# A change to a kernel

A Trainium2 kernel in raw Bass. Each change is traced through the code before it is run; then its result is given, and at the end why.

## The inputs

From the reference program:

~~~python
D_MODEL = 1024
BATCH = 1
SEQ = 256
DEPTH = 1
MEM_LEN = 256
MOBA_HEADS = D_MODEL // 128
MOBA_HEAD_DIM = 64
MOBA_WIDTH = MOBA_HEADS * MOBA_HEAD_DIM
MOBA_BLOCK = 256
MOBA_TOPK = 3
MOBA_Q_CHUNK = 32
GLA_HEADS = 4
GLA_VAL_DIM = (D_MODEL // 2) // GLA_HEADS
GLA_KEY_DIM = GLA_VAL_DIM // 2
GLA_K_WIDTH = GLA_HEADS * GLA_KEY_DIM
GLA_V_WIDTH = GLA_HEADS * GLA_VAL_DIM
GLA_GATE_RANK = 16
GLA_GATE_TEMP = 16.0
GLA_CHUNK = 64
MIX_WIDTH = MOBA_WIDTH + GLA_V_WIDTH
IN_SPLITS = (MOBA_WIDTH, MOBA_WIDTH, MOBA_WIDTH, GLA_K_WIDTH, GLA_K_WIDTH, GLA_V_WIDTH, GLA_V_WIDTH, GLA_GATE_RANK)
IN_WIDTH = 3 * MOBA_WIDTH + 2 * GLA_K_WIDTH + 2 * GLA_V_WIDTH + GLA_GATE_RANK
XATTN_HEADS = 4
XATTN_HEAD_DIM = D_MODEL // XATTN_HEADS
D_FF = 4 * D_MODEL
LN_EPS = 1e-5
RMS_EPS = 1e-6
DEEPNORM_ALPHA = (2.0 * DEPTH) ** 0.25
DEEPNORM_BETA = (8.0 * DEPTH) ** -0.25
kernel_name = "hymba_moba_gla_deepnorm_layer"
_drawn_inputs = setup_inputs
def setup_inputs(seed: int = 0) -> dict:
    key = jax.random.key(seed)
    ks = jax.random.split(key, 32)
    f32 = jnp.float32
    def nrm(k, shape, fan_in, gain=1.0):
        return jax.random.normal(k, shape, f32) * (gain * fan_in ** -0.5)
    L = DEPTH
    b = DEEPNORM_BETA
    in_gains = (1.0, 1.0, b, 1.0, 1.0, b, 1.0, 1.0)
    pieces = [nrm(ks[10 + i], (L, D_MODEL, w), D_MODEL, g) for i, (w, g) in enumerate(zip(IN_SPLITS, in_gains))]
    w_in = jnp.concatenate(pieces, axis=-1)
    xkv = jnp.concatenate([nrm(ks[20], (L, D_MODEL, D_MODEL), D_MODEL), nrm(ks[21], (L, D_MODEL, D_MODEL), D_MODEL, b)], axis=-1)
    return {
        "x": jax.random.normal(ks[0], (BATCH, SEQ, D_MODEL), f32),
        "mem": jax.random.normal(ks[1], (BATCH, MEM_LEN, D_MODEL), f32),
        "w_in": w_in,
        "w_gate_up": nrm(ks[2], (L, GLA_GATE_RANK, GLA_K_WIDTH), GLA_GATE_RANK),
        "b_gate": 0.1 * jax.random.normal(ks[3], (L, GLA_K_WIDTH), f32),
        "gla_norm_g": 1.0 + 0.02 * jax.random.normal(ks[4], (L, GLA_VAL_DIM), f32),
        "w_mix_o": nrm(ks[5], (L, MIX_WIDTH, D_MODEL), MIX_WIDTH, b),
        "ln1_g": 1.0 + 0.02 * jax.random.normal(ks[6], (L, D_MODEL), f32),
        "ln1_b": 0.02 * jax.random.normal(ks[7], (L, D_MODEL), f32),
        "w_xq": nrm(ks[8], (L, D_MODEL, D_MODEL), D_MODEL),
        "w_xkv": xkv,
        "w_xo": nrm(ks[9], (L, D_MODEL, D_MODEL), D_MODEL, b),
        "ln2_g": 1.0 + 0.02 * jax.random.normal(ks[22], (L, D_MODEL), f32),
        "ln2_b": 0.02 * jax.random.normal(ks[23], (L, D_MODEL), f32),
        "w_ff1": nrm(ks[24], (L, D_MODEL, D_FF), D_MODEL, b),
        "w_ff2": nrm(ks[25], (L, D_FF, D_MODEL), D_FF, b),
        "ln3_g": 1.0 + 0.02 * jax.random.normal(ks[26], (L, D_MODEL), f32),
        "ln3_b": 0.02 * jax.random.normal(ks[27], (L, D_MODEL), f32),
    }
def setup_inputs(seed=0):
    import zlib
    import numpy as np
    out = dict(_drawn_inputs(seed))
    spreads = {}
    factors = {'w_gate_up': 2.839,
     'b_gate': 7.089,
     'gla_norm_g': 25.296,
     'ln1_g': 2.716,
     'ln1_b': 2.861,
     'ln2_g': 7.664,
     'ln2_b': 7.863,
     'ln3_g': 7.821,
     'ln3_b': 8.73}
    for name, (base, spread) in spreads.items():
        noise = np.random.default_rng([zlib.crc32(name.encode()), seed]).standard_normal(out[name].shape)
        drawn = base * np.exp(spread * noise) if base else spread * noise
        out[name] = __import__('jax').numpy.asarray(drawn.astype(out[name].dtype))
    for name, factor in factors.items():
        out[name] = (out[name] * factor).astype(out[name].dtype)
    return out
~~~

## The kernel

This version passes the check below. Parts that the changes do not touch are left out, as marked.

~~~python
from contextlib import ExitStack
import numpy as np
import concourse.bass as bass
from concourse import mybir
D = 1024
S = 256
P = 128
HA, DA = 8, 64
HG, DK, DV = 4, 64, 128
CHUNK = 64
RANK = 16
HX, DX = 4, 256
F = 4 * D
GATE_TEMP = 16.0
LN_EPS, RMS_EPS = 1e-5, 1e-6
ALPHA = 2.0 ** 0.25
QA, KA, VA, QG, KG, VG, RG, GL = 0, 512, 1024, 1536, 1792, 2048, 2560, 3072
LEVELS = [64, 32, 16, 8, 4, 2, 1]
SLOPES = [2.0 ** (-8.0 * (h + 1) / HA) for h in range(HA)]
MASKED = -1e36
# ... lines 21 to 26 stand in the diff
    c[:, C_ID:C_ID + P] = np.eye(P)
    q, k = np.arange(P)[:, None], np.arange(S)[None, :]
    c[:, C_DIST:C_DIST + P] = np.where(k[:, :P] <= q, k[:, :P] - q, MASKED)
    c[:, C_DIST + P:C_DIST + 3 * P] = np.where(k <= q + P, k - q - P, MASKED)
    s, t = np.arange(P)[:, None], np.arange(P)[None, :]
    for n, w in enumerate(LEVELS):
        own = (s // (2 * w) == t // (2 * w)) & (s % (2 * w) < w) & (t % (2 * w) >= w)
        c[:, C_MASK + n * P:C_MASK + (n + 1) * P] = own
    return c
CHUNKS = [
    ("w_in", "cols", QG), ("w_in", "cols", QA), ("w_in", "cols", KA), ("w_in", "cols", VA),
    ("w_in", "cols", VG), ("w_in", "cols", RG),
    ("w_xkv", "cols", 0), ("w_xkv", "cols", 512), ("w_xkv", "cols", 1024),
    ("w_mix_o", "rows", 0), ("w_mix_o", "rows", 512),
    ("w_xkv", "cols", 1536),
    ("w_xq", "cols", 0), ("w_xq", "cols", 512),
# ... lines 43 to 83 left out
FILL = {}
# ... lines 85 to 89 left out
FF_BASE = [sum(b == bank for b, _ in FILL.values()) for bank in range(8)]
def build(nc, x, xT, memT, w_in, w_glr, w_gate_up, b_gate, gla_norm_g, w_mix_o, ln1_g, ln1_b, w_xq, w_xkv,
# ... lines 92 to 97 left out
    with ctx:
        def sb(name, shape, dt=f32):
            return ctx.enter_context(nc.sbuf_tensor(name, shape, dt))
        def sem(name):
            return ctx.enter_context(nc.semaphore(name))
        raw = sb("raw", [P, RAW, 2048])
        w_hi = sb("w_hi", [P, 2, 2, 2048], f32r)
        w_lo = sb("w_lo", [P, 2, 2, 2048], f32r)
        actA = sb("actA", [P, 2, 8, S], f32r)
        actA_hi, actA_lo = actA[:, 0], actA[:, 1]
        actB_hi = sb("actB_hi", [P, 8, S], f32r)
        actB_lo = sb("actB_lo", [P, 8, S], f32r)
        X = sb("X", [P, 2, D])
        wglr = sb("wglr", [P, 8, RANK])
        wgu = sb("wgu", [2 * RANK, 256])
        glrT = sb("glrT", [2 * RANK, S])
        bgate = sb("bgate", [P, 2])
        headsel = sb("headsel", [P, 2])
        gnorm = sb("gnorm", [P, DV])
        negmax = sb("negmax", [P, 2 * HA])
        sums = sb("sums", [P, 2 * HA])
        rsums = sb("rsums", [P, 2 * HA])
        diag = sb("diag", [P, 8])
        ssq = sb("ssq", [P, 8])
        meansq = sb("meansq", [P, 8])
        rms = sb("rms", [P, 8])
        minus_half = sb("minus_half", [P, 8])
        stats = sb("stats", [P, 3, 2, 2, 6])
        mv = sb("mv", [P, 3, 2, 2])
        vareps = sb("vareps", [P, 3, 2, 1])
        rstd = sb("rstd", [P, 3, 2, 1])
        cmax = sb("cmax", [P, 2 * HX])
# ... lines 130 to 135 stand in the diff
            probsT = first.enter_context(nc.sbuf_tensor("probsT", [P, HA * 384], f32))
            qk = first.enter_context(nc.sbuf_tensor("qk", [P, 2048], f32))
            values = first.enter_context(nc.sbuf_tensor("values", [P, 2048], f32))
            gla = first.enter_context(nc.sbuf_tensor("gla", [P, 2560], f32))
            att = first.enter_context(nc.sbuf_tensor("att", [P, 1536], f32))
            reset = first.enter_context(nc.sbuf_tensor("reset", [P, 512], f32))
            qkdiag = first.enter_context(nc.sbuf_tensor("qkdiag", [P, 512], f32))
        again = sb("again", [P, N_CONST + 2 * HA * 384 + 2048 + 2048 + 2560 + 1536 + 512 + 512], f32r)
# ... lines 144 to 166 left out
        lng = probs[:, 2048:3072]
        memv = probsT[:, 0:2048].rearrange("p (t n) -> p t n", t=2)
        lnb = probsT[:, 2048:3072]
# ... lines 170 to 175 left out
        mem_lo_pieces = [shared("probs", 512 * h, 512 * h + 512) for h in range(HX)] \
            + [shared("probsT", m * D + c * 512, m * D + (c + 1) * 512) for c in range(2) for m in range(2)]
# ... lines 178 to 186 left out
        bank = [ctx.enter_context(nc.psum_tensor(f"bank{b}", [P, 512], f32)) for b in range(8)]
        bank_full = [sem(f"bank_full{b}") for b in range(8)]
        bank_free = [sem(f"bank_free{b}") for b in range(8)]
        raw_in = [sem(f"raw_in{r}") for r in range(RAW)]
        hi_done = sem("hi_done")
        lo_done = sem("lo_done")
        early_in = [sem(f"early_in{n}") for n in range(8)]
        wglr_zeroed, wglr_hi, wglr_lo = map(sem, ("wglr_zeroed", "wglr_hi", "wglr_lo"))
        early_hi, early_lo = sem("early_hi"), sem("early_lo")
        pool_lo = sem("pool_lo")
        rows_used = sem("rows_used")
        wglr_in, wgu_in, const_in, small_in, x_in = map(sem, ("wglr_in", "wgu_in", "const_in", "small_in", "x_in"))
        ln_in = [sem(f"ln_in{n}") for n in range(3)]
        out_done = sem("out_done")
        dve_link, act_link, pool_link = sem("dve_link"), sem("act_link"), sem("pool_link")
        zabs_done, softplus_done, cum_done = map(sem, ("zabs_done", "softplus_done", "cum_done"))
        reset_done, att_zeroed, headsel_done, half_done = map(sem, ("reset_done", "att_zeroed", "headsel_done", "half_done"))
        lev_q_zeroed = sem("lev_q_zeroed")
        bias_done, score_done, exp_done, prob_done = map(sem, ("bias_done", "score_done", "exp_done", "prob_done"))
        mix_hi = sem("mix_hi")
        expr_done, gate_done = sem("expr_done"), sem("gate_done")
        expo_done, decay_done, lev_done, qkdiag_done = map(sem, ("expo_done", "decay_done", "lev_done", "qkdiag_done"))
        ssq_done, meansq_done, rms_done, glao_done = map(sem, ("ssq_done", "meansq_done", "rms_done", "glao_done"))
# ... lines 210 to 215 stand in the diff
        cq_hi_done, cT_hi_done = sem("cq_hi_done"), sem("cT_hi_done")
        cross_hi = sem("cross_hi")
        small_done, sq_done, hid_hi, hid_lo = map(sem, ("small_done", "sq_done", "hid_hi", "hid_lo"))
        def wait_full(eng, name):
            b, before = FILL[name]
            eng.wait_ge(bank_full[b], before + 1)
            return bank[b]
        def freed(name):
            return bank_free[FILL[name][0]]
        def wait_out(eng, name):
            b, before = FILL[name]
            eng.wait_ge(bank_free[b], before + 1)
        def wait_lo(eng, u):
            if u < EARLY:
                eng.wait_ge(early_lo, early_count(u, 2048))
            elif u in POOL_UNITS:
# ... lines 232 to 240 left out
        def _(sp):
            def chunk_source(c, half):
                name, kind, at = CHUNKS[c]
                w = weights[name]
                if kind == "cols":
                    return w[half * 512:(half + 1) * 512, at:at + 512].rearrange("(a p) n -> p a n", p=P)
                return w[at + half * 256:at + (half + 1) * 256, :].rearrange("(a p) n -> p a n", p=P)
            def load(u, src, tiles):
                if u >= RAW:
                    wait_lo(sp, u - RAW)
                sp.dma_start(half_view(u).rearrange("p (a n) -> p a n", a=tiles), src).then_inc(raw_in[u % RAW], 16)
            def load_chunk(c):
                for half in range(2):
                    load(unit(c, half), chunk_source(c, half), 4 if CHUNKS[c][1] == "cols" else 2)
            def load_ln(n):
                g, b = ln_rows[n]
                sp.dma_start(lng, g.partition_broadcast(P)).then_inc(ln_in[n], 16)
                sp.dma_start(lnb, b.partition_broadcast(P)).then_inc(ln_in[n], 16)
            for p in range(4):
                sp.dma_start(raw[:, 0, 512 * p:512 * p + 512].rearrange("p (a s) -> p a s", a=2),
                             xT.rearrange("(a p) s -> p a s", p=P)[:, 2 * p:2 * p + 2, :]).then_inc(early_in[2 * p], 16)
                sp.dma_start(raw[:, 1 + p // 2, 1024 * (p % 2):1024 * (p % 2) + 1024].rearrange("p (a n) -> p a n", a=2),
                             chunk_source(0, p // 2)[:, 2 * (p % 2):2 * (p % 2) + 2, :]).then_inc(early_in[2 * p + 1], 16)
            sp.dma_start(wglr[:].rearrange("p a n -> p (a n)"), w_glr).then_inc(wglr_in, 16)
            load_chunk(1)
            sp.dma_start(const[:], consts).then_inc(const_in, 16)
# ... lines 267 to 270 left out
            sp.dma_start(X[:], x.rearrange("(t p) n -> p t n", p=P)).then_inc(x_in, 16)
# ... lines 272 to 275 left out
            sp.wait_ge(bank_full[FILL["pv1"][0]], FILL["pv1"][1] + 1)
# ... lines 277 to 280 left out
            def load_ff1(u, g):
                sp.dma_start(raw[:, u % RAW, :].rearrange("p (a n) -> p a n", a=4),
                             ff1_src[u % 2][:, :, bass.ds(g * 512, 512)]).then_inc(raw_in[u % RAW], 16)
            def load_ff2(u, g):
                sp.dma_start(raw[:, u % RAW, :].rearrange("p (a n) -> p a n", a=2),
                             w_ff2[bass.ds(g * 512 + (u % 2) * 256, 256), :].rearrange("(a p) n -> p a n", p=P))\
                    .then_inc(raw_in[u % RAW], 16)
            for c, source, g in ((C_FF1_0, load_ff1, 0), (C_FF1_1, load_ff1, 1), (C_FF2_0, load_ff2, 0)):
                for half in range(2):
                    u = unit(c, half)
                    wait_lo(sp, u - RAW)
                    source(u, g)
                if c == C_FF1_0:
                    sp.wait_ge(ln_done, 4)
                    load_ln(1)
            u0 = unit(C_LOOP, 0)
            with sp.Fori(0, G // 2 - 1) as i:
                for n in range(4):
                    for half in range(2):
                        k = 2 * n + half
                        sp.wait_ge(lo_done, i * 8 + lo_count(u0 + k - RAW))
                        if n % 2 == 0:
                            load_ff1(u0 + k, i * 2 + 2 + n // 2)
                        else:
                            load_ff2(u0 + k, i * 2 + 1 + n // 2)
            for half in range(2):
                u = unit(C_LAST, half)
                wait_lo(sp, u - RAW)
# ... lines 309 to 320 stand in the diff
            pool.memset(minus_half[:], -0.5).then_inc(half_done, 1)
            pool.wait_ge(pool_link, 1)
            pool.memset(reset[:, :].rearrange("p (c s) -> p c s", s=CHUNK)[:, :, 0:1], 0.0).then_inc(reset_done, 1)
            pool.memset(headsel[:], 0.0).then_inc(pool_link, 1)
            pool.wait_ge(pool_link, 2)
            pool.memset(headsel[0:64, 0:1], 1.0).then_inc(headsel_done, 1)
            pool.wait_ge(headsel_done, 1)
            pool.memset(headsel[64:128, 1:2], 1.0).then_inc(headsel_done, 1)
# ... lines 329 to 331 left out
            for h in range(HA):
                pool.tensor_scalar(probsT[:, h * 384:(h + 1) * 384], const[:, C_DIST:C_DIST + 384],
                                   SLOPES[h] * DA ** 0.5, None, ALU.mult).then_inc(bias_done, 1)
            wait_out(pool, "qg")
            wait_out(pool, "kg")
            pool.tensor_tensor(qkdiag[:], qgT, kgT, ALU.mult).then_inc(qkdiag_done, 1)
# ... lines 338 to 343 left out
            for n in range(len(LEVELS) + 1):
# ... lines 345 to 350 left out
                if n >= 2:
                    b, before = FILL[f"lv{n - 2}"]
                    pool.wait_ge(bank_full[b], before + 1)
                if n < 2:
                    pool.wait_ge(bank_full[FILL["score7"][0]], FILL["score7"][1] + 1)
                pool.tensor_tensor(part(lev[n % 2], 0), part(kgT, 0), part(expo[n % 2], 0), ALU.mult).then_inc(lev_done, 1)
                if n == len(LEVELS):
                    pool.tensor_tensor(part(lev[n % 2], 1), part(qgT, 1), part(expo[n % 2], 1), ALU.mult)\
                        .then_inc(lev_done, 1)
                else:
                    for r in range(2):
                        own = slice(64 * r, 64 * r + 64)
# ... lines 363 to 365 left out
                        pool.tensor_tensor(lev_q[n % 2][own, :, r, :].rearrange("p a (b w) -> p a b w", w=w), q, e,
                                           ALU.mult).then_inc(lev_done, 1)
            pool.wait_ge(small_in, 32)
            for t in range(2):
                wait_out(pool, f"rg{t}")
                v = sg[:, t, :].rearrange("p (h n) -> p h n", h=HG)
                pool.tensor_tensor(v, v, gnorm[:, :].unsqueeze(1).to_broadcast([P, HG, DV]), ALU.mult)\
                    .then_inc(gate_done, 1)
            def lo_half(u, half):
                cut = slice(half * 1024, (half + 1) * 1024)
                pool.wait_ge(hi_done, hi_count(u))
                pool.tensor_tensor(w_lo[:, 0, 1, cut], half_view(u)[:, cut], w_hi[:, 0, 1, cut].bitcast(f32),
                                   ALU.subtract).then_inc(pool_lo, 1)
# ... lines 379 to 383 left out
            for n in range(3):
                if n == 1:
                    pool.wait_ge(ln_done, 4)
# ... lines 387 to 389 left out
                for t in range(2):
                    pool.wait_ge(var_done, 2 * n + t + 1)
                    pool.tensor_tensor(rstd[:, n, t, :], vareps[:, n, t, :], minus_half[:, 0:1], ALU.pow)\
                        .then_inc(rstd_done, 1)
                    if n == 1 and t == 0:
                        lo_half(unit(C_FF1_0, 1), 1)
                    if n == 1 and t == 0:
                        wait_out(pool, "yt01")
                        pool.wait_ge(xT_hi, 6)
# ... lines 399 to 404 stand in the diff
                act.wait_ge(raw_in[u % RAW], raw_count(u))
                if chunk is not None and chunk >= 2:
                    before = chunk - 2
                    if before in ROWS_END:
                        act.wait_ge(rows_used, ROWS_END[before])
                    elif before in CHUNK_END:
                        wait_full(act, CHUNK_END[before])
                    else:
                        act.wait_ge(bank_full[3], FF_BASE[3] + 1)
                act.copy(dst, half_view(u)).then_inc(hi_done, 1)
            def hi_half(c, half):
                hi(unit(c, half), w_hi[:, c % 2, half, :], c)
            def evacuate(name, dst, scale=None):
# ... lines 418 to 420 left out
                return act.mul(dst, b[:, :], scale).then_inc(freed(name), 1)
            act.wait_ge(half_done, 1)
            act.copy(diag[:], minus_half[:])
            first_hi = early(actA_hi, w_hi)
# ... lines 425 to 439 left out
            act.copy(glrT[:], bank[4][0:2 * RANK, 0:S]).then_inc(freed("glr"), 1)
# ... lines 441 to 446 left out
            act.activation(zabs, zabs, ACT.Ln, bias=1.0).then_inc(softplus_done, 1)
# ... lines 448 to 451 left out
            def exps(h):
                for t, (a, b) in enumerate(((0, P), (P, 3 * P))):
# ... lines 454 to 458 left out
                    act.activation(v, v, ACT.Exp, bias=negmax[:, 2 * h + t:2 * h + t + 1], scale=-1.0,
# ... lines 460 to 502 left out
            def seed(bank_at, t, c):
                act.mul(bank_at[:, :], X[:, t, c * 512:(c + 1) * 512], ALPHA).then_inc(seeded, 1)
# ... lines 505 to 531 left out
            for r in range(2):
                b = wait_full(act, f"off{r}")
                act.copy(attoff.rearrange("p (f r) s -> p f r s", r=2)[:, :, r, :],
                         b[:, 0:S].rearrange("p (f s) -> p f s", f=2)).then_inc(freed(f"off{r}"), 1)
# ... lines 536 to 577 left out
            def cexps(h):
                act.wait_ge(cneg_done, h + 1)
                b = wait_full(act, f"cs{h}")
                for t in range(2):
                    i = act.activation(cprobs[:, h, t, :], b[:, t * S:(t + 1) * S], ACT.Exp,
                                       bias=cneg[:, 2 * h + t:2 * h + t + 1], scale=DX ** -0.5,
# ... lines 584 to 600 left out
            def seed_cross(t):
                act.wait_ge(ln_done, 2 * t + 2)
                for c in range(2):
                    wait_out(act, f"xq{2 * t + c}")
                    seed(bank[FILL[f"xo{t}{c}"][0]], t, c)
# ... lines 606 to 622 left out
            def small_terms(f, use):
                for m in range(2):
                    b = 2 * f + m
                    act.wait_ge(bank_full[b], use[b])
                    act.copy(relu[:, f, m * S:(m + 1) * S], bank[b][:, S:2 * S]).then_inc(small_done, 1)
            def hid(g2, f, n):
                act.wait_ge(sq_done, n)
                act.copy(actB_hi[:, 4 * g2 + 2 * f:4 * g2 + 2 * f + 2, :],
                         relu[:, f, :].rearrange("p (m s) -> p m s", m=2)).then_inc(hid_hi, 1)
            def hi_loop(k, half, i):
# ... lines 633 to 636 left out
                else:
                    act.wait_ge(bank_full[3], i * 2 + (FF_BASE[3] + 1 + k // 2))
                act.copy(w_hi[:, (C_LOOP + k) % 2, half, :], raw[:, u % RAW, :]).then_inc(hi_done, 1)
            def first_relu(t):
                wait_full(act, f"hid{t}")
                act.activation(relu[:, t, :], bank[FILL[f"hid{t}"][0]][:, :], ACT.Relu).then_inc(freed(f"hid{t}"), 1)
# ... lines 643 to 658 left out
            small_terms(0, [n + 1 for n in FF_BASE])
            hi_half(C_FF2_0, 1)
            for t in range(2):
                act.wait_ge(ln_done, 4 + 2 * t + 2)
                for c in range(2):
                    b = 4 + 2 * t + c
                    act.wait_ge(bank_free[b], FF_BASE[b])
                    seed(bank[b], t, c)
            hid(1, 0, 3)
            small_terms(1, [n + 1 for n in FF_BASE])
# ... lines 669 to 671 left out
            with act.Fori(0, G // 2 - 1) as i:
                for g in range(2):
                    n = 4 + 2 * g
                    hi_loop(2 * g + 1, 0, i)
                    act.wait_ge(hid_lo, i * 4 + (n - 3))
                    small_terms(0, [i * 2 + (n + 2 + g) for n in FF_BASE])
                    hi_loop(2 * g + 1, 1, i)
                    hid(g, 0, i * 4 + (n + 1))
                    act.wait_ge(hid_lo, i * 4 + (n - 2))
                    small_terms(1, [i * 2 + (n + 2 + g) for n in FF_BASE])
# ... lines 682 to 687 stand in the diff
            def link(ins):
                chain[0] += 1
                ins.then_inc(dve_link, 1)
                dve.wait_ge(dve_link, chain[0])
            def lo(u, dst, hi_part):
                dve.wait_ge(hi_done, hi_count(u))
                dve.tensor_tensor(dst, half_view(u), hi_part.bitcast(f32), ALU.subtract).then_inc(lo_done, 1)
            def lo_half(c, half):
                lo(unit(c, half), w_lo[:, c % 2, half, :], w_hi[:, c % 2, half, :])
            flat = "p a s -> p (a s)"
            first_hi, first_lo = early(actA_hi, w_hi), early(actA_lo, w_lo)
            for n, (u, _, a, b) in enumerate(EARLY_CUTS):
                dve.wait_ge(early_hi, n + 1)
                dve.tensor_tensor(first_lo[u][:, a:b], raw[:, u, a:b], first_hi[u][:, a:b].bitcast(f32), ALU.subtract)\
                    .then_inc(early_lo, 1)
            dve.wait_ge(wglr_hi, 1)
            dve.tensor_tensor(wglr_split[:, :, RANK:2 * RANK], wglr[:], wglr_split[:, :, 0:RANK].bitcast(f32),
                              ALU.subtract).then_inc(wglr_lo, 1)
# ... lines 706 to 710 left out
            for f in range(2):
                i = dve.tensor_scalar(zlin[:, f * S:(f + 1) * S], b[:, f * S:(f + 1) * S], bgate[:, f:f + 1], None, ALU.add)
                i.then_inc(freed("z") if f == 1 else dve_link, 1)
            chain[0] += 1
            dve.wait_ge(dve_link, chain[0])
            wait_out(dve, "z")
            dve.scalar_tensor_tensor(zabs, zlin, -1.0, zlin, ALU.mult, ALU.max).then_inc(zabs_done, 1)
            lo_half(2, 1)
            dve.wait_ge(softplus_done, 1)
            link(dve.scalar_tensor_tensor(zlin, zlin, 0.0, zabs, ALU.min, ALU.subtract))
            dve.wait_ge(reset_done, 1)
            dve.tensor_tensor_scan(cum, reset[:], zlin, 0.0, ALU.mult, ALU.add).then_inc(cum_done, 1)
            lo_half(3, 0)
            lo_half(3, 1)
            def score(h):
                b = wait_full(dve, f"score{h}")
                dve.wait_ge(bias_done, h + 1)
                for t, (a, e) in enumerate(((0, P), (P, 3 * P))):
                    i = dve.tensor_tensor_reduce(
                        out=probs[:, h * 384 + a:h * 384 + e], in0=b[:, a:e],
                        in1=probsT[:, h * 384 + a:h * 384 + e], scale=-DA ** -0.5, scalar=3e38,
                        op0=ALU.add, op1=ALU.min, accum_out=negmax[:, 2 * h + t:2 * h + t + 1])
                    i.then_inc(score_done if t == 0 else freed(f"score{h}"), 1)
            def norm(h):
                dve.wait_ge(exp_done, 2 * h + 2)
                link(dve.reciprocal(rsums[:, 2 * h:2 * h + 2], sums[:, 2 * h:2 * h + 2]))
                for t, (a, e) in enumerate(((0, P), (P, 3 * P))):
                    v = probs[:, h * 384 + a:h * 384 + e]
                    dve.tensor_scalar(v, v, rsums[:, 2 * h + t:2 * h + t + 1], None, ALU.mult).then_inc(prob_done, 1)
# ... lines 740 to 755 left out
            def exponents(n):
# ... lines 757 to 759 left out
                else:
                    dve.wait_ge(bank_full[FILL["score7"][0]], FILL["score7"][1] + 1)
                if n < len(LEVELS) and LEVELS[n] < CHUNK:
# ... lines 763 to 766 left out
                    link(dve.tensor_tensor(ev[:, :, 0, :], mid, cv[:, :, 0, :], ALU.subtract))
                    dve.tensor_tensor(ev[:, :, 1, :], cv[:, :, 1, :], mid, ALU.subtract).then_inc(expo_done, 1)
# ... lines 769 to 771 left out
                def last(c):
                    return cv[:, :, c, CHUNK - 1:CHUNK].to_broadcast([P, 2, CHUNK])
                if n < len(LEVELS):
                    for c in (0, 2):
                        link(dve.tensor_tensor(ev[:, :, c, :], last(c), cv[:, :, c, :], ALU.subtract))
                    link(dve.tensor_copy(ev[:, :, 1, :], cv[:, :, 1, :]))
                    dve.tensor_copy(ev[:, :, 3, :], cv[:, :, 3, :]).then_inc(expo_done, 1)
                else:
# ... lines 780 to 783 left out
                    dve.tensor_tensor(ev[:, :, 3, :], cv[:, :, 3, :], last(2), ALU.add).then_inc(expo_done, 1)
# ... lines 785 to 796 left out
            def silu(t):
# ... lines 798 to 802 left out
                dve.tensor_tensor(v, v, b[:, :], ALU.mult).then_inc(freed(f"rg{t}"), 1)
            def mix(n, name):
# ... lines 805 to 809 left out
                dve.tensor_tensor(actA_lo[sl], b[:, :].rearrange("p (m s) -> p m s", m=hi_part.shape[1]),
                                  hi_part.bitcast(f32), ALU.subtract).then_inc(freed(name), 1)
# ... lines 812 to 841 left out
            dve.wait_ge(bank_full[b1[0]], b1[1] + 1)
            for t in range(2):
                b = bank[FILL[f"av{t}"][0]]
                for h in range(HG):
# ... lines 846 to 848 left out
                    i.then_inc(dve_link if h < HG - 1 else freed(f"av{t}"), 1)
                chain[0] += HG - 1
            for t in range(2):
                dve.wait_ge(ssq_done, 4 * t + 4)
                dve.wait_ge(dve_link, chain[0])
                dve.tensor_scalar(meansq[:, 4 * t:4 * t + 4], ssq[:, 4 * t:4 * t + 4], 1.0 / DV, RMS_EPS,
                                  ALU.mult, ALU.add).then_inc(meansq_done, 1)
            for t in range(2):
                dve.wait_ge(rms_done, t + 1)
                dve.wait_ge(gate_done, t + 1)
                for h in range(HG):
                    v = vg[:, t, h * DV:(h + 1) * DV]
                    dve.scalar_tensor_tensor(v, v, rms[:, 4 * t + h:4 * t + h + 1], sg[:, t, h * DV:(h + 1) * DV],
                                             ALU.mult, ALU.mult).then_inc(glao_done, 1)
# ... lines 863 to 868 left out
            def half_stats(n, t, c, banks):
                b, full, _ = banks[c]
                dve.wait_ge(full[0], full[1])
                dve.bn_stats(stats[:, n, t, c, :], b[:, :]).then_inc(dve_link, 1)
                chain[0] += 1
            def normalize(n, t, banks):
                dve.wait_ge(dve_link, chain[0])
                link(dve.bn_aggr(mv[:, n, t, :], stats[:, n, t, :, :].rearrange("p c k -> p (c k)")))
                dve.tensor_scalar(vareps[:, n, t, :], mv[:, n, t, 1:2], LN_EPS, None, ALU.add).then_inc(var_done, 1)
                dve.wait_ge(ln_in[n], 32)
                cols = [slice(c * 512, (c + 1) * 512) for c in range(2)]
                kept = [X[:, t, c] if n == 0 else b[:, :] for c, (b, _, _) in zip(cols, banks)]
                for v, c, (b, _, free) in zip(kept, cols, banks):
                    dve.scalar_tensor_tensor(v, b[:, :], mv[:, n, t, 0:1], lng[:, c],
                                             ALU.subtract, ALU.mult).then_inc(free, 1)
                dve.wait_ge(rstd_done, 2 * n + t + 1)
                for v, c, (_, full, free) in zip(kept, cols, banks):
                    dve.wait_ge(free, full[1])
                    dve.scalar_tensor_tensor(X[:, t, c], v, rstd[:, n, t, :], lnb[:, c],
                                             ALU.mult, ALU.add).then_inc(ln_done, 1)
            def layer_norm(n, t, banks):
                for c in range(2):
                    half_stats(n, t, c, banks)
                normalize(n, t, banks)
            def front_banks(t, name):
                return [(bank[FILL[f"{name}{t}{c}"][0]],
                         (bank_full[FILL[f"{name}{t}{c}"][0]], FILL[f"{name}{t}{c}"][1] + 1),
                         freed(f"{name}{t}{c}")) for c in range(2)]
            def xpose(n, name):
# ... lines 898 to 900 left out
                sl = (slice(None), slice(4 * c, 4 * c + 4), slice(t * P, (t + 1) * P))
                dve.tensor_tensor(actA_lo[sl], b[:, :].rearrange("p (m s) -> p m s", m=4),
                                  actA_hi[sl].bitcast(f32), ALU.subtract).then_inc(freed(name), 1)
            dve.wait_ge(x_in, 16)
            layer_norm(0, 0, front_banks(0, "mo"))
            layer_norm(0, 1, front_banks(1, "mo"))
# ... lines 907 to 911 left out
            def piece(k, name=None):
                src = mem_pieces[k] if name is None else wait_full(dve, name)[:, :]
                dve.wait_ge(mem_hi, k + 1)
                dve.tensor_tensor(mem_lo_pieces[k], src, mem_hi_pieces[k].bitcast(f32), ALU.subtract)\
                    .then_inc(mem_lo if name is None else freed(name), 1)
            def cq(h):
                b = wait_full(dve, f"xq{h}")
                dve.wait_ge(cq_hi_done, h + 1)
                sl = (slice(None), slice(2 * h, 2 * h + 2), slice(None))
                dve.tensor_tensor(cq_lo[sl], b[:, :].rearrange("p (m s) -> p m s", m=2),
                                  cq_hi[sl].bitcast(f32), ALU.subtract).then_inc(freed(f"xq{h}"), 1)
            def cT(h):
                b = wait_full(dve, f"cpt{h}")
                dve.wait_ge(cT_hi_done, h + 1)
                dve.tensor_tensor(cprobsT_lo[:, h], b[:, :].rearrange("p (m s) -> p m s", m=2),
                                  cprobsT_hi[:, h].bitcast(f32), ALU.subtract).then_inc(freed(f"cpt{h}"), 1)
# ... lines 928 to 930 left out
            def cmaxes(h):
                b = wait_full(dve, f"cs{h}")
                link(dve.tensor_reduce(cmax[:, 2 * h:2 * h + 2], b[:, :].rearrange("p (t m) -> p t m", t=2),
                                       AX.X, ALU.max))
                dve.tensor_scalar(cneg[:, 2 * h:2 * h + 2], cmax[:, 2 * h:2 * h + 2], -DX ** -0.5, None, ALU.mult)\
                    .then_inc(cneg_done, 1)
            def cnorm(h):
                dve.wait_ge(cexp_done, h + 1)
                wait_out(dve, f"cs{h}")
                link(dve.reciprocal(crec[:, 2 * h:2 * h + 2], csum[:, 2 * h:2 * h + 2]))
                for t in range(2):
                    v = cprobs[:, h, t, :]
                    dve.tensor_scalar(v, v, crec[:, 2 * h + t:2 * h + t + 1], None, ALU.mult).then_inc(cprob_done, 1)
            def cross(h):
                b = wait_full(dve, f"cpv{h}")
                dve.wait_ge(cross_hi, h + 1)
                dve.tensor_tensor(actB_lo[:, 2 * h:2 * h + 2, :], b[:, :].rearrange("p (m s) -> p m s", m=2),
                                  actB_hi[:, 2 * h:2 * h + 2, :].bitcast(f32), ALU.subtract)\
# ... lines 949 to 963 left out
            lo_half(14, 1)
            cq(3)
            cmaxes(2)
            cT(1)
            cnorm(2)
            cross(0)
            cmaxes(3)
# ... lines 971 to 979 stand in the diff
            def square(f, small, free):
                for m in range(2):
                    v = relu[:, f, m * S:(m + 1) * S]
                    dve.wait_ge(small_done, small + (2 * f + m + 1))
                    dve.tensor_tensor(v, bank[2 * f + m][:, 0:S], v, ALU.add).then_inc(bank_free[2 * f + m], 1)
                for m in range(2):
                    dve.wait_ge(bank_free[2 * f + m], free[2 * f + m])
                dve.scalar_tensor_tensor(relu[:, f, :], relu[:, f, :], 0.0, relu[:, f, :], ALU.max, ALU.mult)\
                    .then_inc(sq_done, 1)
            def hid(g2, f, n):
                dve.wait_ge(hid_hi, n)
                sl = (slice(None), slice(4 * g2 + 2 * f, 4 * g2 + 2 * f + 2), slice(None))
                dve.tensor_tensor(actB_lo[sl], relu[:, f, :].rearrange("p (m s) -> p m s", m=2),
                                  actB_hi[sl].bitcast(f32), ALU.subtract).then_inc(hid_lo, 1)
            def lo_loop(k, half, i):
# ... lines 995 to 997 left out
                dve.tensor_tensor(w_lo[:, c % 2, half, :], raw[:, u % RAW, :], w_hi[:, c % 2, half, :].bitcast(f32),
                                  ALU.subtract).then_inc(lo_done, 1)
            def first_square(t):
                wait_out(dve, f"hid{t}")
                dve.tensor_tensor(relu[:, t, :], relu[:, t, :], relu[:, t, :], ALU.mult).then_inc(sq_done, 1)
            def first_hid(t):
                b = wait_full(dve, f"ht{t}")
                dve.wait_ge(hid_hi, t + 1)
                dve.tensor_tensor(actB_lo[:, 0:4, t * P:(t + 1) * P], b[:, :].rearrange("p (m s) -> p m s", m=4),
                                  actB_hi[:, 0:4, t * P:(t + 1) * P].bitcast(f32), ALU.subtract)\
                    .then_inc(freed(f"ht{t}"), 1)
            layer_norm(1, 0, front_banks(0, "xo"))
            half_stats(1, 1, 0, front_banks(1, "xo"))
            xpose(4, "yt00")
            half_stats(1, 1, 1, front_banks(1, "xo"))
# ... lines 1013 to 1022 left out
            square(0, 0, [n + 1 for n in FF_BASE])
            lo_half(C_FF2_0, 1)
            hid(1, 0, 3)
            square(1, 0, [n + 1 for n in FF_BASE])
# ... lines 1027 to 1029 left out
            with dve.Fori(0, G // 2 - 1) as i:
                for g in range(2):
                    n = 4 + 2 * g
                    lo_loop(2 * g + 1, 0, i)
                    square(0, i * 8 + (4 + 4 * g), [i * 2 + (n + 2 + g) for n in FF_BASE])
                    lo_loop(2 * g + 1, 1, i)
                    hid(g, 0, i * 4 + (n + 1))
                    square(1, i * 8 + (4 + 4 * g), [i * 2 + (n + 2 + g) for n in FF_BASE])
# ... lines 1038 to 1046 stand in the diff
                b, before = FILL[name]
                if before:
                    pe.wait_ge(bank_free[b], before)
                return bank[b]
            def full(name):
                return bank_full[FILL[name][0]]
            def three(dst, stat, mov, start, stop, on=False):
                pe.matmul(dst, stat[0], mov[0], start=start, stop=False, skip_group_check=on)
                pe.matmul(dst, stat[0], mov[1], start=False, stop=False, skip_group_check=on)
                return pe.matmul(dst, stat[1], mov[0], start=False, stop=stop, skip_group_check=on)
            def turn(dst, src, first):
                return pe.matmul(dst, src, ident, start=first, stop=True, is_transpose=True, skip_group_check=True)
            def weight(c, k, a, b):
                return [w[:, c % 2, k // 4, (k % 4) * 512 + a:(k % 4) * 512 + b] for w in (w_hi, w_lo)]
            def weight_rows(c, k, a, b):
                return [w[:, c % 2, k // 2, (k % 2) * 1024 + a:(k % 2) * 1024 + b] for w in (w_hi, w_lo)]
            A, B = (actA_hi, actA_lo), (actB_hi, actB_lo)
            def features(c, step, src, name, ready=None, between=None):
                b = begin(name)
                for m in range(2):
                    if m == 1 and between is not None:
                        between()
                    for k in range(8):
# ... lines 1070 to 1073 left out
                        i = three(b[:, m * S:(m + 1) * S], weight(c, k, (2 * step + m) * P, (2 * step + m + 1) * P),
                                  [a[:, k, :] for a in src], m == 0 and k == 0, k == 7, on=True)
                i.then_inc(full(name), 1)
            def tokens(c, t, src, name, between={}):
                b = begin(name)
                for k in range(8):
# ... lines 1080 to 1083 left out
                    i = three(b[:, :], [a[:, k, t * P:(t + 1) * P] for a in src], weight(c, k, 0, 512), k == 0, k == 7)
                i.then_inc(full(name), 1)
            def rows(c, part, src, names, base, seeds, between={}):
                for t in range(2):
                    for n in range(2):
                        b = bank[FILL[names[2 * t + n]][0]]
                        if part == 0:
                            pe.wait_ge(seeded, seeds + 2 * t + n + 1)
                        for k in range(4):
# ... lines 1093 to 1096 left out
                            i = three(b[:, :], [a[:, base + k, t * P:(t + 1) * P] for a in src],
                                      weight_rows(c, k, n * 512, (n + 1) * 512), False, part == 1 and k == 3, on=True)
                        if part == 1:
                            i.then_inc(full(names[2 * t + n]), 1)
                        elif t == 1 and n == 1:
                            i.then_inc(rows_used, 1)
            pe.wait_ge(reset_done, 1)
            for _ in range(WARM_UP):
                pe.matmul(bank[7][:, :], reset[:, 0:P], reset[:, :], start=True, stop=True)
            banks = [begin("qg"), begin("kg")]
            for k in range(8):
                unit_w, end = 1 + k // 4, 512 * (k % 4) + 512
                if k >= 2:
                    end = 1024 * (k % 4 // 2) + 1024
                if k < 2 or k % 2 == 0:
                    pe.wait_ge(early_lo, early_count(0, 512 * (k // 2) + 512))
                    pe.wait_ge(early_hi, early_count(unit_w, end))
                stat = [weight(0, k, m * P, (m + 1) * P) for m in range(4)]
                dst = [banks[m // 2][:, (m % 2) * S:(m % 2 + 1) * S] for m in range(4)]
# ... lines 1116 to 1119 left out
                if k < 2 or k % 2 == 0:
                    pe.wait_ge(early_lo, early_count(unit_w, end))
# ... lines 1122 to 1127 left out
            for k in range(8):
                pe.matmul(b[:, 0:S], wglr_split[:, k, :], actA_hi[:, k, :], start=k == 0, stop=False)
                i = pe.matmul(b[:, 0:S], wglr_split[:, k, :], actA_lo[:, k, :], start=False, stop=k == 7)
# ... lines 1131 to 1135 left out
            for f in range(2):
                i = pe.matmul(b[:, f * S:(f + 1) * S], wgu[:, f * P:(f + 1) * P], glrT[:], start=True, stop=True)
# ... lines 1138 to 1242 left out
            def transpose_x(n, t, name, halves=(0, 1)):
                for c in halves:
                    b = begin(f"{name}{t}{c}")
                    pe.wait_ge(ln_done, 4 * n + 2 * t + c + 1)
# ... lines 1247 to 1251 left out
            tokens(11, 1, B, "xv11", between={4: lambda: transpose_x(0, 1, "xt")})
            def keys(h):
                return [v.rearrange("p (m s) -> p m s", m=2) for v in (mem_hi_pieces[h], mem_lo_pieces[h])]
            def cscore(h):
                b = begin(f"cs{h}")
                wait_out(pe, f"xq{h}")
                for t in range(2):
                    for d in range(2):
                        i = three(b[:, t * S:(t + 1) * S],
# ... lines 1261 to 1263 left out
            def ctranspose(h):
                b = begin(f"cpt{h}")
                pe.wait_ge(cprob_done, 2 * h + 2)
                for m in range(2):
                    for t in range(2):
                        i = pe.transpose(b[:, m * S + t * P:m * S + (t + 1) * P], cprobs[:, h, t, m * P:(m + 1) * P], ident)
                i.then_inc(full(f"cpt{h}"), 1)
            def cvalues(h):
                b = begin(f"cpv{h}")
                wait_out(pe, f"cpt{h}")
                for d in range(2):
                    for m in range(2):
                        k, at = 4 + 2 * (h // 2) + m, h % 2 * DX + d * P
                        i = three(b[:, d * S:(d + 1) * S],
# ... lines 1278 to 1303 left out
            rows(14, 0, B, xo, 0, 4, between={
# ... lines 1305 to 1308 left out
            rows(15, 1, B, xo, 4, 4, between={(3, 2): lambda: transpose_x(1, 0, "yt", [0]), (3, 3): lambda: transpose_x(1, 0, "yt", [1])})
# ... lines 1310 to 1320 left out
            def ff1(par, lo_need, free_need, between=None):
                for m in range(4):
                    b = bank[m]
                    pe.wait_ge(bank_free[m], free_need[m])
                    cols = [(k // 4, slice((k % 4) * 512 + m * P, (k % 4) * 512 + (m + 1) * P)) for k in range(8)]
                    for k in range(8):
                        if m == 0 and k % 4 == 0:
                            pe.wait_ge(lo_done, lo_need[k // 4])
                        pe.matmul(b[:, :].rearrange("p (h s) -> p h s", h=2), w_hi[:, par, cols[k][0], cols[k][1]],
                                  actA[:, :, k, :], start=k == 0, stop=False, skip_group_check=True)
                    for k in range(8):
                        i = pe.matmul(b[:, S:2 * S], w_lo[:, par, cols[k][0], cols[k][1]], actA_hi[:, k, :],
                                      start=False, stop=k == 7, skip_group_check=True)
                    i.then_inc(bank_full[m], 1)
                    if m == 1 and between is not None:
                        between()
            def ff2(g2, par, lo_need, hid_need=None, first=False, last=False):
                if not first:
                    pe.wait_ge(hid_lo, hid_need)
                for t in range(2):
                    for n in range(2):
                        b = bank[4 + 2 * t + n]
                        if first:
                            pe.wait_ge(seeded, 8 + 2 * t + n + 1)
                        for k in range(4):
                            if t == 0 and n == 0 and k % 2 == 0:
                                pe.wait_ge(lo_done, lo_need[k // 2])
                            i = three(b[:, :], [a[:, 4 * g2 + k, t * P:(t + 1) * P] for a in B],
                                      [w[:, par, k // 2, (k % 2) * 1024 + n * 512:(k % 2) * 1024 + (n + 1) * 512]
                                       for w in (w_hi, w_lo)], False, last and k == 3, on=True)
                        if last:
                            i.then_inc(bank_full[4 + 2 * t + n], 1)
                if not last:
                    i.then_inc(rows_used, 1)
            def need(c):
                return [lo_count(unit(c, half)) for half in range(2)]
            ff1(C_FF1_1 % 2, need(C_FF1_1), FF_BASE, between=transpose_hidden)
            ff2(0, C_FF2_0 % 2, need(C_FF2_0), first=True)
            with pe.Fori(0, G // 2 - 1) as i:
                for g in range(2):
                    c = C_LOOP + 2 * g
                    ff1(c % 2, [i * 8 + n for n in need(c)], [i * 2 + (n + 1 + g) for n in FF_BASE])
                    ff2(1 - g, (c + 1) % 2, [i * 8 + n for n in need(c + 1)], i * 4 + (2 + 2 * g))
            ff2(1, C_LAST % 2, need(C_LAST), 2 * G - 2, last=True)
def kernel(**inputs):
# ... lines 1366 to 1378 left out
    out = nc.dram_tensor("out", (S, D), mybir.dt.float32, kind="ExternalOutput").ap()
    build(nc, out=out, **args)
    result = run_bass_kernel_spmd(nc, [arrays], core_ids=[0]).results[0]["out"]
    return result.reshape(1, S, D)
~~~

## The check

Each version is built for the chip and then run in the instruction-level simulator with its race detector on. The run must end, and the outputs must be finite and agree with the reference within bounds. A version can fail by a data race, a semaphore race, a deadlock, NaN or inf, wrong values, a read of memory that it has not written, or a refusal by the build. The simulator fills memory that was never written with NaN and refuses most reads of bytes that still belong to an earlier tile.

## Change 1, to the kernel above

~~~diff
--- before.py
+++ after.py
@@ -21,6 +21,7 @@
 C_ID, C_DIST, C_MASK = 0, P, P + 3 * P
 N_CONST = C_MASK + len(LEVELS) * P
 WARM_UP = 3
+CUT = 800
 G = 8
 def shape_constants():
     c = np.zeros((P, N_CONST), np.float32)
@@ -130,6 +131,7 @@
         cneg = sb("cneg", [P, 2 * HX])
         csum = sb("csum", [P, 2 * HX])
         crec = sb("crec", [P, 2 * HX])
+        negmean = sb("negmean", [P, 1])
         with ExitStack() as first:
             const = first.enter_context(nc.sbuf_tensor("const", [P, N_CONST], f32))
             probs = first.enter_context(nc.sbuf_tensor("probs", [P, HA * 384], f32))
@@ -210,6 +212,7 @@
         var_done, rstd_done, ln_done = map(sem, ("var_done", "rstd_done", "ln_done"))
         seeded = sem("seeded")
         yT_lo = sem("yT_lo")
+        negmean_done, shifted, scaled = map(sem, ("negmean_done", "shifted", "scaled"))
         xT_hi = sem("xT_hi")
         cneg_done, cexp_done, cprob_done = map(sem, ("cneg_done", "cexp_done", "cprob_done"))
         mem_hi, mem_lo = sem("mem_hi"), sem("mem_lo")
@@ -309,12 +312,10 @@
                 load_ff2(u, G - 1)
             sp.wait_ge(ln_done, 8)
             load_ln(2)
-            for t in range(2):
-                for n in range(2):
-                    sp.wait_ge(ln_done, 8 + 2 * t + n + 1)
-                    cols = slice(n * 512, (n + 1) * 512)
-                    sp.dma_start(out[t * P:(t + 1) * P, cols], X[:, t, cols]).then_inc(out_done, 16)
-            sp.wait_ge(out_done, 64)
+            for n, (t, a, b) in enumerate(((0, 0, 512), (0, 512, D), (1, 0, 512), (1, 512, CUT))):
+                sp.wait_ge(ln_done, 8 + n + 1)
+                sp.dma_start(out[t * P:(t + 1) * P, a:b], X[:, t, a:b]).then_inc(out_done, 16)
+            sp.wait_ge(out_done, 80)
         @block.gpsimd
         def _(pool):
             pool.memset(reset[:], 1.0).then_inc(pool_link, 1)
@@ -399,6 +400,12 @@
                         sl = (slice(None), slice(4, 8), slice(0, P))
                         pool.tensor_tensor(actA_lo[sl], yT_half, actA_hi[sl].bitcast(f32), ALU.subtract)\
                             .then_inc(yT_lo, 1)
+            end = X[:, 1, CUT:D]
+            pool.wait_ge(shifted, 1)
+            pool.wait_ge(ln_in[2], 32)
+            pool.tensor_tensor(end, end, lng[:, CUT:D], ALU.mult).then_inc(scaled, 1)
+            pool.wait_ge(shifted, 2)
+            pool.tensor_tensor(end, end, lnb[:, CUT:D], ALU.add).then_inc(scaled, 1)
         @block.scalar
         def _(act):
             def hi(u, dst, chunk=None):
@@ -682,6 +689,14 @@
                     hi_loop(2 * g + 2, 0, i)
                     hid(g, 1, i * 4 + (n + 2))
                     hi_loop(2 * g + 2, 1, i)
+            act.wait_ge(negmean_done, 1)
+            act.wait_ge(bank_full[7], FF_BASE[7] + 1)
+            act.activation(X[:, 1, CUT:D], bank[7][:, CUT - 512:512], ACT.Identity, bias=negmean[:]).then_inc(shifted, 1)
+            act.wait_ge(scaled, 1)
+            act.wait_ge(rstd_done, 6)
+            act.mul(X[:, 1, CUT:D], X[:, 1, CUT:D], rstd[:, 2, 1, :]).then_inc(shifted, 1)
+            act.wait_ge(scaled, 2)
+            act.dma_start(out[P:S, CUT:D], X[:, 1, CUT:D]).then_inc(out_done, 16)
         @block.vector
         def _(dve):
             chain = [0]
@@ -971,9 +986,9 @@
             cross(1)
             cT(2)
             cnorm(3)
+            lo_half(15, 0)
             cross(2)
             cT(3)
-            lo_half(15, 0)
             lo_half(15, 1)
             cross(3)
             lo_half(C_FF1_0, 0)
@@ -1038,9 +1053,24 @@
                     lo_loop(2 * g + 2, 0, i)
                     hid(g, 1, i * 4 + (n + 2))
                     lo_loop(2 * g + 2, 1, i)
-            for t in range(2):
-                layer_norm(2, t, [(bank[4 + 2 * t + c], (bank_full[4 + 2 * t + c], FF_BASE[4 + 2 * t + c] + 1), bank_free[4 + 2 * t + c])
-                                  for c in range(2)])
+            layer_norm(2, 0, [(bank[4 + c], (bank_full[4 + c], FF_BASE[4 + c] + 1), bank_free[4 + c]) for c in range(2)])
+            for c in range(2):
+                half_stats(2, 1, c, [(bank[6 + c], (bank_full[6 + c], FF_BASE[6 + c] + 1), bank_free[6 + c]) for c in range(2)])
+            dve.wait_ge(dve_link, chain[0])
+            link(dve.bn_aggr(mv[:, 2, 1, :], stats[:, 2, 1, :, :].rearrange("p c k -> p (c k)")))
+            dve.tensor_scalar(negmean[:], mv[:, 2, 1, 0:1], -1.0, None, ALU.mult).then_inc(negmean_done, 1)
+            dve.tensor_scalar(vareps[:, 2, 1, :], mv[:, 2, 1, 1:2], LN_EPS, None, ALU.add).then_inc(var_done, 1)
+            dve.wait_ge(ln_in[2], 32)
+            parts = [(bank[6][:, :], 0, 512), (bank[7][:, 0:CUT - 512], 512, CUT)]
+            for v, a, b in parts:
+                if a == 512:
+                    dve.wait_ge(shifted, 1)
+                dve.scalar_tensor_tensor(v, v, mv[:, 2, 1, 0:1], lng[:, a:b], ALU.subtract, ALU.mult).then_inc(dve_link, 1)
+                chain[0] += 1
+            dve.wait_ge(rstd_done, 6)
+            for n, (v, a, b) in enumerate(parts):
+                dve.wait_ge(dve_link, chain[0] - 1 + n)
+                dve.scalar_tensor_tensor(X[:, 1, a:b], v, rstd[:, 2, 1, :], lnb[:, a:b], ALU.mult, ALU.add).then_inc(ln_done, 1)
         @block.tensor
         def _(pe):
             def begin(name):
~~~

### Trace

1. The diff, hunk by hunk.
 - `CUT = 800`: a column boundary.
 - `negmean` [P,1]: a new 4-byte SBUF tensor per partition.
 - `negmean_done`, `shifted`, `scaled`: three new semaphores.
 - SP: four stores at (0,0:512), (0,512:1024), (1,0:512), (1,512:800), then a wait on `out_done` of 80.
 - Pool tail: two `tensor_tensor` on X[:,1,800:1024], reading `lng` and `lnb`.
 - ACT tail: bank 7 columns 288:512 go to X, then a multiply by `rstd`, then a store.
 - DVE: `lo_half(15, 0)` moves ahead of `cross(2)` and `cT(3)`.
 - DVE tail: `layer_norm(2, 1, ...)` is written out, ending at column 800.

2. Space. Printed tensors in bytes per partition: `again` 16768×4 = 67072; `w_hi` and `w_lo` 65536; `actA` 16384; `actB` 16384; `X` 8192; small ones about 3950. That is 177518 plus RAW×8192. With RAW = 4 it is 210286, against about 208 KiB = 212992; RAW = 5 would not fit, so RAW is at most 4. The value of RAW and lines 144 to 166 are left out. The printed slack is at least about 2 KB and the new `negmean` is 4 bytes, so nothing printed shows an overflow.

3. Store coverage and counts. Row tile 0 gets 0:512 and 512:1024. Row tile 1 gets 0:512 and 512:800 from SP, and 800:1024 from `act.dma_start(out[P:S, CUT:D], ...)`. The five regions are disjoint and complete. SP waits `ln_done` at 9, 10, 11, 12. The two earlier norms give 8, `layer_norm(2, 0)` gives 9 and 10, and the final `enumerate(parts)` loop gives 11 for columns 0:512 and 12 for 512:800. Each wait matches its store. Five stores of 16 make 80. Can the shared `out_done` be met too early? The Trainium skill warns about intermediate values when several DMAs share a semaphore; the only wait here is for the full total, which needs every increment.

4. Circular waits in the tail. DVE: two `half_stats`, `bn_aggr`, `negmean_done` 1, `var_done` 6, the bank 6 multiply, then a wait for `shifted` 1. Pool: the n = 2, t = 1 trip waits `var_done` for 2·2+1+1 = 6 and raises `rstd_done` to 6 before `pool.wait_ge(shifted, 1)`. ACT: `negmean_done` 1, bank 7 full, `shifted` 1; then `scaled` 1 from Pool; then `rstd_done` 6; then `shifted` 2; then `scaled` 2. DVE raises both `negmean_done` and `var_done` before it first waits on `shifted`, so ACT and Pool can always proceed. `ln_in[2]` comes from `load_ln(2)` after `ln_done` 8, before any of these waits. No cycle.

5. Bank 7 among three engines. PE ends with `i.then_inc(bank_full[4 + 2 * t + n], 1)` on bank 7, and ACT waits for `FF_BASE[7] + 1`, the value that `half_stats` uses. DVE reads all of bank 7 in `bn_stats`. Can ACT's read overlap that? `dve.wait_ge(dve_link, chain[0])` covers both `bn_stats`; `bn_aggr` is linked; only then does `negmean` issue and signal. So `bn_stats` has completed. The next DVE access to bank 7 is the write of columns 0:288, guarded by `if a == 512: dve.wait_ge(shifted, 1)`. While ACT reads bank 7, DVE touches only bank 6. No collision, which disjoint columns alone would not have prevented according to the Trainium skill's PSUM page.

6. X[:,1,800:1024]. Could ACT overwrite normalized values still in use? Their readers are `seed` on ACT and the PE transposes. `seed` precedes `seeded`, on which PE waits before `ff2(first=True)`; the last `ff2` raises `bank_full[7]` after that and after the transposes. DVE's layer-norm-1 write is covered by ACT's wait of `ln_done` ≥ 4+2+2 = 8 before seeding. ACT's first write is therefore ordered after all of them. DVE's final writes stop at column 800. Afterwards the region alternates: ACT write, `shifted` 1, Pool multiply, `scaled` 1, ACT multiply, `shifted` 2, Pool add, `scaled` 2, ACT store. Each handoff is a semaphore on the producing instruction.

7. Constants read by Pool and ACT. `lng` and `lnb` are written by two SP DMAs of 16 on `ln_in[2]`, and Pool waits for 32, thus both full transfers. SP reloads only after `ln_done` 8, and no later write to them is printed. `rstd[:, 2, 1, :]` is written by Pool, and ACT waits `rstd_done` 6. `negmean` is written by DVE before its signal.

8. DVE same-engine reads. `negmean` and `vareps` read `mv` after the `link` wait. With C the chain before `parts`, the multiplies raise `dve_link` to C+1 and C+2. The last loop waits `chain[0] - 1 + n`, which is C+1 and then C+2. DVE is strict FIFO, so C+1 means the bank 6 result has landed. The same count could not come from the second multiply first. The dropped bank_free increments on banks 6 and 7 have no later waiter in the printed tail.

9. Operand legality. Pool touches X, `lng` and `lnb`, all fp32 SBUF, and no PSUM. `scalar_tensor_tensor` has one PSUM tensor input and an fp32 PSUM or SBUF output. ACT reads PSUM with a [P,1] fp32 bias; the Trainium skill says ACTIVATE accepts per-partition scale and bias, and lists identity among the cheap filler functions. Whether `act.mul` takes the [P,1] `rstd` operand is not shown by the other printed calls, which pass floats, but an ACTIVATE scale may be such an operand. ACT may issue plain DMAs.

10. Arithmetic. ACT forms x − mean, Pool multiplies by the gain, ACT by `rstd`, and Pool adds the bias. It equals ((x − mean)·g)·rstd + b of the DVE path. In the comprehension inside `half_stats(2, 1, c, ...)`, the inner `c` has its own scope, so `banks[c]` picks bank 6 and then 7.

11. The moved `lo_half(15, 0)`. It writes `w_lo[:, 1, 0]`, last used by chunk 13, whose consumer is the second half of `w_xq`. It waits for `hi_done`, and `cq(3)` earlier on DVE already waits for `xq3` to be full, so PE has finished with it. The order of `lo_done` increments remains 14/1, 15/0, 15/1, so `lo_count` still holds. Could it deadlock, because ACT's `hi_half(15, 0)` sits behind work needing `cross(2)` or `cT(3)`? DVE has finished `cT(2)` and `cnorm(3)`, so PE's third value product and fourth transpose have those inputs. A cycle would need a bank freed only by `cross(2)` or `cT(3)` ahead of that ACT copy. ACT's order there and the `FILL` table are left out, so this stays open, but no printed line produces the cycle.

12. Weighing. The riskiest new access is ACT reading bank 7 beside DVE; `negmean_done` and `dve.wait_ge(shifted, 1)` close both sides. Remaining risks are the unseen ACT order around the moved `lo_half`, then the pointer scale of `act.mul`. No fault follows from the printed lines; the forecast is that the check passes.

Verdict before the run: it passes the check (chance of passing: 84 in 100).

### Result

The version passed the check. It also gave the right result on a Trainium2 chip.

## Why change 1 passed

A near version failed with a data race:

~~~text
PsumBankConflict: PSUM bank conflict (core 0): DVE READ(bank7) and the earlier PE WRITE(bank7) both use PSUM bank 7, partitions 0-31, and nothing orders them: the earlier instruction is PE instruction #2275 and engine DVE is only synchronized with PE instructions through #2269.
Prior Instruction I-3650 :  PE Matmult out=[dt.float32@bank7_set+256:[[512, 128], [1, 256]]] in=[dt.float32r@w_hi_set+7936:[[8192, 128], [1, 256]], dt.float32r@actB_lo_set+1920:[[2048, 128], [1, 128]]] start_tensor_calc=False stop_tensor_calc=True tile_size=(128, 128) tile_position=(0, 0)  update:S[bank_full7]++1
[cut]
~~~

From that version to this one (the hunks that bear on the fault; one other is left out):

~~~diff
--- before.py
+++ after.py
@@ -214,5 +213,5 @@
         seeded = sem("seeded")
         yT_lo = sem("yT_lo")
-        left_full, negmean_done, shifted, scaled = map(sem, ("left_full", "negmean_done", "shifted", "scaled"))
+        negmean_done, shifted, scaled = map(sem, ("negmean_done", "shifted", "scaled"))
         xT_hi = sem("xT_hi")
         cneg_done, cexp_done, cprob_done = map(sem, ("cneg_done", "cexp_done", "cprob_done"))
@@ -1056,14 +1055,8 @@
                     lo_loop(2 * g + 2, 1, i)
             layer_norm(2, 0, [(bank[4 + c], (bank_full[4 + c], FF_BASE[4 + c] + 1), bank_free[4 + c]) for c in range(2)])
-            for q in range(4):
-                b = 6 + q // 2
-                if q == 2:
-                    dve.wait_ge(left_full, 1)
-                else:
-                    dve.wait_ge(bank_full[b], FF_BASE[b] + 1)
-                dve.bn_stats(stats_end[:, q, :], bank[b][:, q % 2 * 256:q % 2 * 256 + 256]).then_inc(dve_link, 1)
-                chain[0] += 1
+            for c in range(2):
+                half_stats(2, 1, c, [(bank[6 + c], (bank_full[6 + c], FF_BASE[6 + c] + 1), bank_free[6 + c]) for c in range(2)])
             dve.wait_ge(dve_link, chain[0])
-            link(dve.bn_aggr(mv[:, 2, 1, :], stats_end[:, :, :].rearrange("p c k -> p (c k)")))
+            link(dve.bn_aggr(mv[:, 2, 1, :], stats[:, 2, 1, :, :].rearrange("p c k -> p (c k)")))
             dve.tensor_scalar(negmean[:], mv[:, 2, 1, 0:1], -1.0, None, ALU.mult).then_inc(negmean_done, 1)
             dve.tensor_scalar(vareps[:, 2, 1, :], mv[:, 2, 1, 1:2], LN_EPS, None, ALU.add).then_inc(var_done, 1)
@@ -1071,4 +1064,6 @@
             parts = [(bank[6][:, :], 0, 512), (bank[7][:, 0:CUT - 512], 512, CUT)]
             for v, a, b in parts:
+                if a == 512:
+                    dve.wait_ge(shifted, 1)
                 dve.scalar_tensor_tensor(v, v, mv[:, 2, 1, 0:1], lng[:, a:b], ALU.subtract, ALU.mult).then_inc(dve_link, 1)
                 chain[0] += 1
@@ -1378,6 +1373,5 @@
                         if first:
                             pe.wait_ge(seeded, 8 + 2 * t + n + 1)
-                        end = last and t == 1 and n == 1
-                        for k in range(2 if end else 4):
+                        for k in range(4):
                             if t == 0 and n == 0 and k % 2 == 0:
                                 pe.wait_ge(lo_done, lo_need[k // 2])
@@ -1385,12 +1379,5 @@
                                       [w[:, par, k // 2, (k % 2) * 1024 + n * 512:(k % 2) * 1024 + (n + 1) * 512]
                                        for w in (w_hi, w_lo)], False, last and k == 3, on=True)
-                        if end:
-                            for a in range(0, 512, 256):
-                                for k in range(2, 4):
-                                    i = three(b[:, a:a + 256], [v[:, 4 * g2 + k, t * P:(t + 1) * P] for v in B],
-                                              [w[:, par, k // 2, (k % 2) * 1024 + n * 512 + a:(k % 2) * 1024 + n * 512 + a + 256]
-                                               for w in (w_hi, w_lo)], False, k == 3, on=True)
-                                i.then_inc(left_full if a == 0 else bank_full[7], 1)
-                        elif last:
+                        if last:
                             i.then_inc(bank_full[4 + 2 * t + n], 1)
                 if not last:
~~~

The riskiest place is bank 7, which PE, ACT and DVE all use in the tail. The Trainium skill's PSUM page decides it: two engines may not access the same bank and 32-partition quadrant at once, even in disjoint columns.

Against PE, `half_stats` runs `dve.wait_ge(full[0], full[1])` with `bank_full[7]`, raised only after PE's last matmul there. ACT waits on the same semaphore.

The near version signalled after the first 256 columns: `i.then_inc(left_full if a == 0 else bank_full[7], 1)`. Its DVE ran `dve.wait_ge(left_full, 1)` and then `bn_stats`, while PE still had columns 256:512 to write. The message fits: DVE is synchronized through #2269, and the unordered write is #2275 at `bank7_set+256`, updating `bank_full7`. Two `k` trips of three matmuls make those six. The message does not print the DVE instruction; likely it is the `q == 2` `bn_stats`.

Against ACT, `negmean_done` follows both `bn_stats`, so ACT's read comes after them. `dve.wait_ge(shifted, 1)` holds DVE's rewrite of `bank[7][:, 0:CUT - 512]` until ACT has read `bank[7][:, CUT - 512:512]`. The near version lacked that wait too; a second conflict there is likely, but not run.

The trace in hindsight. The forecast was right. Step 5 decided it, naming both guards: the full-bank wait before `bn_stats`, and `negmean_done` with `shifted` between DVE and ACT.

Step 9 claims more than the printed lines show in "the other printed calls, which pass floats": `act.mul(dst,` … `scale)` in `evacuate` passes a parameter whose values are not printed; only `ALPHA` in `seed` is a visible float.

The other counts hold on recount: 16768 words in `again`, `out_done` 80, `ln_done` 9 to 12, `rstd_done` 6.

Step 2's total and step 11's ACT order rested on left-out lines. The passes settle that this build fits, that `act.mul` takes `rstd[:, 2, 1, :]`, and that the moved `lo_half(15, 0)` makes no deadlock.

To carry over. When a tail splits one PSUM bank among PE, ACT and DVE by columns, check that each handoff waits until the other engine's earlier accesses to that bank, in any column, are complete; disjoint columns do not separate them.
